# A change to a kernel

A Trainium2 kernel in Tile. Each change is traced through the code before it is run; then its result is given, and at the end why.

## The inputs

From the reference program:

~~~python
D_MODEL = 2048
BATCH = 1
SEQ = 256
DEPTH = 2
HEAD_DIM = 128
N_HEADS = D_MODEL // HEAD_DIM
BRANCH_WIDTH = N_HEADS * HEAD_DIM
DSWA_PATTERNS = ((128, 1), (512, 4), (2048, 16))
N_GROUPS = 3
DSWA_QBLOCK = 128
MOBA_BLOCK = 256
MOBA_TOPK = 3
MOBA_QCHUNK = 16
N_MIXERS = 2
N_A = (DEPTH + 1) // 2
N_B = DEPTH // 2
A_IN_WIDTH = (3 * N_GROUPS + 1) * BRANCH_WIDTH
B_IN_WIDTH = 4 * BRANCH_WIDTH
EPS = 1e-6
NEG = -1e30
kernel_name = "hybrid_dilated_moba_adaln_trunk"
_drawn_inputs = setup_inputs
def setup_inputs(seed: int = 0) -> dict:
    key = jax.random.key(seed)
    ks = jax.random.split(key, 10)
    f32 = jnp.float32
    x = jax.random.normal(ks[0], (BATCH, SEQ, D_MODEL), f32)
    c = jax.random.normal(ks[1], (BATCH, D_MODEL), f32)
    norm_w = 1.0 + 0.02 * jax.random.normal(ks[2], (DEPTH, D_MODEL), f32)
    mod_w = jax.random.normal(ks[3], (DEPTH, D_MODEL, 3 * D_MODEL), f32) * (0.5 * D_MODEL ** -0.5)
    mod_b = 0.02 * jax.random.normal(ks[4], (DEPTH, 3 * D_MODEL), f32)
    a_w_in = jax.random.normal(ks[5], (N_A, D_MODEL, A_IN_WIDTH), f32) * D_MODEL ** -0.5
    a_w_out = jax.random.normal(ks[6], (N_A, BRANCH_WIDTH, D_MODEL), f32) * BRANCH_WIDTH ** -0.5
    b_w_in = jax.random.normal(ks[7], (N_B, D_MODEL, B_IN_WIDTH), f32) * D_MODEL ** -0.5
    b_w_out = jax.random.normal(ks[8], (N_B, BRANCH_WIDTH, D_MODEL), f32) * BRANCH_WIDTH ** -0.5
    final_norm_w = 1.0 + 0.02 * jax.random.normal(ks[9], (D_MODEL,), f32)
    return {"x": x, "c": c, "norm_w": norm_w, "mod_w": mod_w, "mod_b": mod_b,
            "a_w_in": a_w_in, "a_w_out": a_w_out, "b_w_in": b_w_in, "b_w_out": b_w_out,
            "final_norm_w": final_norm_w}
def setup_inputs(seed=0):
    import zlib
    import numpy as np
    out = dict(_drawn_inputs(seed))
    spreads = {}
    factors = {'norm_w': 8.0, 'mod_b': 4.903, 'final_norm_w': 2.791}
    for name, (base, spread) in spreads.items():
        noise = np.random.default_rng([zlib.crc32(name.encode()), seed]).standard_normal(out[name].shape)
        drawn = base * np.exp(spread * noise) if base else spread * noise
        out[name] = __import__('jax').numpy.asarray(drawn.astype(out[name].dtype))
    for name, factor in factors.items():
        out[name] = (out[name] * factor).astype(out[name].dtype)
    return out
~~~

## The kernel

This version passes the check below.

~~~python
import itertools
import math
from contextlib import ExitStack
import numpy as np
import concourse.bass as bass
import concourse.tile as tile
from concourse import mybir
from concourse.masks import make_identity
from concourse._compat import with_exitstack
F32 = mybir.dt.float32
F32R = mybir.dt.float32r
AF = mybir.ActivationFunctionType
ALU = mybir.AluOpType
AX = mybir.AxisListType
P = 128
S = 256
D = 2048
KC = D // P
H = 16
DH = 128
EPS = 1e-6
SCALE = DH ** -0.5
GC = 512
NB = 4
SLOPES = [2.0 ** (-8.0 * (i + 1) / H) for i in range(H)]
MASKED = -1.0e33
def distance_masks():
    m = np.arange(P)
    def block(tq, tk, rule):
        d = tq[:, None] - tk[None, :]
        return np.where(rule(d), -d.astype(np.float32), np.float32(MASKED)).astype(np.float32)
    near = lambda d: (d >= 0) & (d <= 128)
    every = lambda n: (lambda d: (d >= 0) & (d % n == 0))
    even, odd, low, high = 2 * m, 2 * m + 1, m, m + P
    cols = [block(even, even, near), block(even, odd, near), block(even, even, every(4)), block(even, even, every(16)),
            block(odd, even, near), block(odd, odd, near)]
    cols += [block(q, k, lambda d: d >= 0) for q, k in ((low, low), (high, low), (high, high))]
    return np.ascontiguousarray(np.concatenate(cols, axis=1))
@with_exitstack
def trunk_kernel(ctx: ExitStack, tc: tile.TileContext, x, c, small_w, mod_t, weights, final_norm_w, dmask, out, laid_out):
    nc = tc.nc
    pool = lambda name, bufs, **k: ctx.enter_context(tc.tile_pool(name=name, bufs=bufs, **k))
    const = pool("const", 1)
    hpool = pool("hpool", 1)
    ypool = pool("ypool", 1)
    rawp = pool("rawp", 5)
    wp = pool("wp", NB)
    tp = pool("tp", 3)
    ptp = pool("ptp", 2)
    tmpp = pool("tmpp", 1)
    small = pool("small", 4)
    actp = pool("actp", 1)
    PS = bass.MemoryType.PSUM
    dram = pool("dram", 1, space=bass.MemoryType.DRAM)
    ps_acc = pool("ps_acc", 4, space=PS)
    ps_s = pool("ps_s", 1, space=PS)
    ps_t = pool("ps_t", 1, space=PS)
    ps_o = pool("ps_o", 1, space=PS)
    ps_y = pool("ps_y", 1, space=PS)
    ctx.enter_context(tc.manual_schedule())
    x_v = x[0].rearrange("(m a) d -> m a d", a=2)
    x_h = x[0].rearrange("(a p) d -> p a d", a=2)
    out_h = out[0].rearrange("(a p) d -> p a d", a=2)
    xnT = [ypool.tile([P, 8, S], F32, name=f"xnT{i}", tag=f"y{i}") for i in range(2)]
    xin = [ypool.tile([P, D], F32, name=f"xin{i}", tag=f"y{2 + i}") for i in range(2)]
    c_row = [actp.tile([P, 1024], F32, name=f"c{i}", tag=f"a{8 + i}") for i in range(2)]
    for i in range(2):
        nc.scalar.dma_start(c_row[i][0:1], c[:, i * 1024:(i + 1) * 1024])
    smalls = const.tile([P, 128], F32, name="smalls")
    nc.sync.dma_start(smalls, small_w)
    nwT, mbT = smalls[:, 0:2 * KC], smalls[:, 2 * KC:]
    gate = [const.tile([P, 1024], F32, name=f"gate{i}") for i in range(2)]
    dm = const.tile([P, 9 * P], F32, name="dm")
    ones = const.tile([P, P], F32, name="ones")
    nc.gpsimd.memset(ones, 1.0)
    ident = const.tile([P, P], F32, name="ident")
    make_identity(nc, ident)
    nhalf = const.tile([P, 2], F32, name="nhalf")
    nc.gpsimd.memset(nhalf, -0.5)
    cb = [const.tile([P, 512], F32, name=f"cb{i}") for i in range(4)]
    eps = const.tile([P, 1], F32, name="eps")
    nc.gpsimd.memset(eps, EPS)
    modq = const.tile([P, 96, 4], F32, name="modq")
    modc = const.tile([P, 96], F32, name="modc")
    sc0 = const.tile([P, KC], F32, name="sc0")
    abB = const.tile([P, KC], F32, name="abB")
    ssp = const.tile([P, 8], F32, name="ssp")
    ssb = const.tile([P, 2], F32, name="ssb")
    for i, (p, t) in enumerate(zip((ps_y, ps_t, ps_s, ps_o), "ytso")):
        pcb = p.tile([P, 512], F32, name="pcb", tag=t)
        nc.tensor.matmul(pcb, ones[0:1], c_row[i // 2][0:1, i % 2 * 512:(i % 2 + 1) * 512], start=True, stop=True)
        nc.scalar.activation(cb[i], pcb, AF.Silu)
    warm_ps = ps_acc.tile([P, GC], F32, name="acc", tag="acc")
    def warm(n):
        for _ in range(n):
            nc.tensor.matmul(warm_ps, ones, cb[0], start=True, stop=True, skip_group_check=True)
    slots = {}
    def slot(i, name, dtype=F32):
        if i < 12:
            return actp.tile([P, 1024], dtype, name=name, tag=f"a{i}")
        y = 2 + (i - 12) // 2
        if i % 2 == 0:
            slots[y] = ypool.tile([P, 2048], F32, name=f"ext{y}", tag=f"y{y}")
        return slots[y][:, (i % 2) * 1024:(i % 2 + 1) * 1024]
    early_raw = itertools.cycle((gate[0], gate[1], dm[:, 0:1024]))
    def mod_unit(layer, b, half):
        early = layer == 0 and b < 32 and b % 16 > 0
        raw = next(early_raw) if early else rawp.tile([P, 1024], F32, name="raw", tag="raw")
        nc.sync.dma_start(raw, mod_t[layer, b, half])
        m = 48 * layer + b
        for i in range(2):
            part, q = raw[:, i * 512:(i + 1) * 512], 2 * half + i
            nc.vector.tensor_tensor_reduce(part, part, cb[q], 1.0, 0.0 if q else mbT[:, m:m + 1],
                                           ALU.mult, ALU.add, modq[:, m, q:q + 1])
    def mod_sums(m, n, step=1):
        cols = slice(m, m + (n - 1) * step + 1, step)
        nc.vector.tensor_reduce(modc[:, cols], modq[:, cols], axis=AX.X, op=ALU.add)
    scratch = {}
    def gate_of(n):
        return gate[n // 2][:, n % 2 * 512:(n % 2 + 1) * 512]
    def gate_write(layer):
        scratch[layer] = dram.tile([KC, P], F32, name=f"gate_rows{layer}", tag=f"g{layer}")
        pt = ps_y.tile([P, 512], F32, name="pgt", tag="y")
        nc.tensor.transpose(pt[:KC, :P], modc[:, 48 * layer + 32:48 * layer + 48], ident)
        rows = small.tile([P, P], F32, name="grows", bufs=1)
        nc.scalar.activation(rows[:KC], pt[:KC, :P], AF.Copy)
        nc.gpsimd.dma_start(scratch[layer], rows[:KC])
    def gate_read(layer):
        for i in range(2):
            rows = scratch[layer][8 * i:8 * i + 8].rearrange("(o b) p -> o (b p)", o=1)
            nc.gpsimd.dma_start(gate[i], rows.to_broadcast([P, 1024]))
    def add_pieces(i0, i1, layer, part):
        for n in range(32):
            at(i0 + n * (i1 - i0) // 32, mod_unit, layer, 16 * part + n // 2, n % 2)
        if part == 2:
            at(i1 + 1, mod_sums, 48 * layer + 32, 16)
            at(i1 + 8, gate_write, layer)
            at(i1 + 10, gate_read, layer)
    def scale_b():
        mod_sums(48, 32)
        nc.vector.tensor_tensor(abB, modc[:, 64:80], nwT[:, KC:], op=ALU.mult)
    def rstd_of(ss, n):
        r = small.tile([P, 2], F32, name="rstd")
        nc.vector.tensor_scalar(r[:, :n], ss, 1.0 / D, EPS, op0=ALU.mult, op1=ALU.add)
        nc.gpsimd.tensor_tensor(r[:, :n], r[:, :n], nhalf[:, :n], op=ALU.pow)
        return r
    def split(dst, src):
        hi = dst[:, :, 0]
        nc.scalar.activation(hi, src, AF.Copy)
        nc.vector.tensor_tensor(dst[:, :, 1], src, hi.bitcast(F32), op=ALU.subtract)
    start_r = []
    def start_rstd(tt):
        ss = small.tile([P, 2], F32, name="ss0")
        sq = tmpp.tile([P, 1024], F32, name="sq", tag="tmp")
        st = small.tile([P, 1], F32, name="ss1")
        if tt == 0:
            for i in range(2):
                xi = xin[tt][:, i * 1024:(i + 1) * 1024]
                nc.vector.tensor_tensor_reduce(sq, xi, xi, 1.0, 0.0, ALU.mult, ALU.add, ss[:, i:i + 1])
            nc.vector.tensor_tensor(st, ss[:, 0:1], ss[:, 1:2], op=ALU.add)
            start_r.append(rstd_of(st, 1))
            return
        for i in range(2):
            nc.scalar.activation(sq, xin[tt][:, i * 1024:(i + 1) * 1024], AF.Square, accum_out=ss[:, i:i + 1])
            nc.scalar.activation(st, ss[:, i:i + 1], AF.Identity, scale=1.0 / D, bias=st if i else eps)
        r = small.tile([P, 2], F32, name="rstd")
        nc.gpsimd.tensor_tensor(r[:, 0:1], st, nhalf[:, 0:1], op=ALU.pow)
        start_r.append(r)
    def start_first(tt):
        xc = xin[tt][:, 0:P]
        nc.scalar.activation(xc, xc, AF.Copy, scale=start_r[tt][:, 0:1])
        if tt == 0:
            slots["first"] = ps_s.tile([P, 512], F32, name="pxt", tag="s")
        pt = slots["first"]
        nc.tensor.transpose(pt[:, tt * P:(tt + 1) * P], xc, ident)
        if tt == 1:
            nc.scalar.activation(xnT[0][:, 0], pt[:, 0:S], AF.Copy)
    def start_cols(g):
        return slice(max(4 * g, 1), 4 * g + 4)
    def start_scale(g, tt):
        k = start_cols(g)
        xc = xin[tt][:, k.start * P:k.stop * P]
        nc.gpsimd.tensor_scalar(xc, xc, start_r[tt][:, 0:1], None, op0=ALU.mult)
    def start_transpose(g, tt):
        ks = start_cols(g)
        n = ks.stop - ks.start
        pt = (ps_s, ps_o)[tt].tile([P, 512], F32, name="pxt", tag="so"[tt])
        for b in range(n):
            k = ks.start + b
            nc.tensor.transpose(pt[:, b * P:(b + 1) * P], xin[tt][:, k * P:(k + 1) * P], ident)
        nc.scalar.activation(xnT[g // 2][:, ks.start % 8:ks.start % 8 + n, tt * P:(tt + 1) * P],
                             pt[:, :n * P].rearrange("p (k t) -> p k t", k=n), AF.Copy)
    hA = hpool.tile([P, KC, 2, S], F32R, name="hA", tag="h")
    def rows_ready(k):
        mod_sums(k, 2, 16)
        sc, sh = sc0[:, k:k + 1], modc[:, k:k + 1]
        nc.vector.tensor_tensor(sc, modc[:, 16 + k:17 + k], nwT[:, k:k + 1], op=ALU.mult)
        src = xnT[k // 8][:, k % 8]
        hf = tmpp.tile([P, S], F32, name="hf", tag="tmp")
        if k:
            nc.scalar.activation(hA[:, k, 0], src, AF.Identity, scale=sc, bias=sh)
        else:
            nc.vector.tensor_scalar(hA[:, k, 0], src, sc, sh, op0=ALU.mult, op1=ALU.add)
        nc.scalar.activation(hf, src, AF.Identity, scale=sc, bias=sh)
        if k == 0:
            finish_converts(slice(0, 1))
        nc.vector.tensor_tensor(hA[:, k, 1], hf, hA[:, k, 0].bitcast(F32), op=ALU.subtract)
    def moving(ps, st, kcs, w, tts, first, last, halves=(0, 1)):
        wh, wl = w
        for tt in tts:
            for i, kc in zip(halves, kcs):
                o = ps[tt]
                hi, lo = (st(kc)[:, n, tt * P:(tt + 1) * P] for n in range(2))
                f, l = first and kc == kcs[0], last and kc == kcs[-1]
                nc.tensor.matmul(o, hi, wh[:, i], start=f, stop=False, skip_group_check=True)
                nc.tensor.matmul(o, hi, wl[:, i], start=False, stop=False, skip_group_check=True)
                nc.tensor.matmul(o, lo, wh[:, i], start=False, stop=l, skip_group_check=True)
    def stationary(ps, st, kc, w, i, first, last):
        wh, wl = w
        hi, lo = st(kc)[:, 0, :], st(kc)[:, 1, :]
        for h in range(4):
            o = ps[h // 2][:, h % 2 * S:(h % 2 + 1) * S]
            wc = slice(h * P, (h + 1) * P)
            nc.tensor.matmul(o, wh[:, i, wc], hi, start=first and h % 2 == 0, stop=False, skip_group_check=True)
            nc.tensor.matmul(o, wh[:, i, wc], lo, start=False, stop=False, skip_group_check=True)
            nc.tensor.matmul(o, wl[:, i, wc], hi, start=False, stop=last, skip_group_check=True)
    def stationary_heads(st, us, ws, hs, ps_of, low_first):
        cols = lambda h: slice(h * P, (h + 1) * P)
        parts = [(h, u, i) for h in hs for u in range(len(us)) for i in range(2)]
        def high():
            for h, u, i in parts:
                both = st(2 * us[u] + i).rearrange("p a t -> p (a t)")
                nc.tensor.matmul(ps_of(h), ws[u][0][:, i, cols(h)], both, start=us[u] == 0 and i == 0,
                                 stop=low_first and us[u] == 7 and i == 1, skip_group_check=True)
        def low():
            for h, u, i in parts:
                nc.tensor.matmul(ps_of(h)[:, 0:S], ws[u][1][:, i, cols(h)], st(2 * us[u] + i)[:, 0, :], start=False,
                                 stop=not low_first and us[u] == 7 and i == 1, skip_group_check=True)
        for f in (low, high) if low_first else (high, low):
            f()
    units, steps, tasks, first_tasks, conv = [], [], {}, {}, {}
    def add_unit(w, u, n0, hold=None, after=-1):
        return add_halves([(w, 2 * u, n0), (w, 2 * u + 1, n0)], hold, after)
    def add_halves(halves, hold=None, after=-1):
        laid_out.append(halves)
        units.append({"hold": hold, "after": after, "first": None, "last": None})
        return len(units) - 1
    def add_step(ns, pe):
        i = len(steps)
        steps.append((ns, pe))
        for n in ns if isinstance(ns, tuple) else (ns,):
            if units[n]["first"] is None:
                units[n]["first"] = i
            units[n]["last"] = i
        return i
    def at(i, f, *a):
        tasks.setdefault(i, []).append((f, a))
    def at_once(i, f, *a):
        first_tasks.setdefault(i, []).append((f, a))
    to_finish = []
    def convert(n, halves=False):
        raw = rawp.tile([P, 2, GC], F32, name="raw", tag="raw")
        nc.sync.dma_start(raw, weights[n].rearrange("p (c n) -> p c n", c=2))
        if units[n]["hold"] is None:
            wh = wp.tile([P, 2, GC], F32R, name="wh")
            wl = wp.tile([P, 2, GC], F32R, name="wl")
        else:
            wh, wl = (slot(i, "held", F32R).rearrange("p (c n) -> p c n", c=2) for i in units[n]["hold"])
        for c in [slice(0, 1), slice(1, 2)] if halves else [slice(0, 2)]:
            nc.scalar.activation(wh[:, c], raw[:, c], AF.Copy)
        to_finish.append((raw, wh, wl))
        conv[n] = (wh, wl)
    def finish_converts(c=slice(0, 2)):
        for raw, wh, wl in to_finish:
            nc.vector.tensor_tensor(wl[:, c], raw[:, c], wh[:, c].bitcast(F32), op=ALU.subtract)
        if c.stop == 2:
            to_finish.clear()
    def plan_conversions():
        ring, held, e, plan = [], {}, -1, {}
        for n, u in enumerate(units):
            if u["hold"] is None:
                free = max(u["after"], units[ring[-NB]]["last"] if len(ring) >= NB else -1)
                ring.append(n)
            else:
                free = max(u["after"], held.get(u["hold"][0], -1))
                held[u["hold"][0]] = u["last"]
            e = max(e, free, u["first"] - 8)
            plan.setdefault(e, []).append(n)
        return plan
    groups = {}
    def group_ps(key):
        if key not in groups:
            groups[key] = [ps_acc.tile([P, GC], F32, name="acc", tag="acc") for _ in range(2)]
        return groups[key]
    def head_ps(key, h):
        return groups.setdefault((key, h), None) or groups.update(
            {(key, h): ps_acc.tile([P, GC], F32, name="acc", tag="acc")}) or groups[key, h]
    act = {}
    ys = {}
    def act_of(l, j, p):
        if (l, j, p) not in act:
            act[l, j, p] = slot(slot_of(l, j, p), f"act{l}{j}{p}")
        return act[l, j, p]
    def heads_of(l, j, p):
        return act[l, j, p].rearrange("p (h t) -> p h t", h=4)
    def tokens_of(l, j, p, hh):
        return act[l, j, p].rearrange("p (a n) -> p a n", a=2)[:, :, hh * P:(hh + 1) * P]
    def y_of(l, j):
        if (l, j) not in ys:
            ys[l, j] = ypool.tile([P, 4, 2, S], F32R, name=f"y{l}{j}", tag=f"y{j}")
        return ys[l, j]
    def bias_exp(ps, dmc, slope, parts, t):
        n, w = len(parts), parts[-1].stop
        l, m, nm = (small.tile([P, 2], F32, name=i, bufs=8 if i == "l" else None) for i in ("l", "m", "nm"))
        nc.vector.scalar_tensor_tensor(t[:, :w], dmc, slope / SCALE, ps[:, :w], op0=ALU.mult, op1=ALU.add)
        for i, c in enumerate(parts):
            nc.vector.tensor_reduce(m[:, i:i + 1], t[:, c], axis=AX.X, op=ALU.max)
        nc.vector.tensor_scalar(nm[:, :n], m[:, :n], -SCALE, None, op0=ALU.mult)
        for i, c in enumerate(parts):
            nc.scalar.activation(t[:, c], t[:, c], AF.Exp, bias=nm[:, i:i + 1], scale=SCALE, accum_out=l[:, i:i + 1])
        return l
    def normalize(t, l, parts):
        n = len(parts)
        rl = small.tile([P, 2], F32, name="rl")
        nc.vector.reciprocal(rl[:, :n], l[:, :n])
        for i, c in enumerate(parts):
            nc.vector.tensor_scalar(t[:, c], t[:, c], rl[:, i:i + 1], None, op0=ALU.mult)
    def transpose_p(t, n):
        pt = ps_t.tile([P, 512], F32, name="pst", tag="t")
        for b in range(n):
            nc.tensor.transpose(pt[:, b * P:(b + 1) * P], t[:, b * P:(b + 1) * P], ident)
        pT = ptp.tile([P, 4, P], F32, name="pT")
        nc.scalar.activation(pT[:, :n], pt[:, :n * P].rearrange("p (b q) -> p b q", b=n), AF.Copy)
        return pT
    def item_a(j, hh, tt, base, offsets):
        st = {}
        head = 4 * j + hh
        tok = slice(tt * P, (tt + 1) * P)
        blocks = [(0, slice(0, S)), (1, tok), (2, tok)]
        order = blocks if tt == 0 else blocks[1:] + blocks[:1]
        parts = [slice(0, 512)]
        def s0():
            ps = ps_s.tile([P, 512], F32, name="pss", tag="s")
            n = 0
            for g, ks in order:
                w = ks.stop - ks.start
                nc.tensor.matmul(ps[:, n:n + w], heads_of("A", j, f"q{g}")[:, hh, tok],
                                 heads_of("A", j, f"k{g}")[:, hh, ks], start=True, stop=True)
                n += w
            st["t"] = tp.tile([P, 512], F32, name="t")
            st["l"] = bias_exp(ps, dm[:, 256 * tt:256 * tt + 512], SLOPES[head], parts, st["t"])
        def s1():
            normalize(st["t"], st["l"], parts)
        def s2():
            st["pT"] = transpose_p(st["t"], 4)
        def s3():
            po = ps_o.tile([P, 512], F32, name="po", tag="o")
            vs = []
            for g, ks in order:
                vs += [tokens_of("A", j, f"v{g}", hh)[:, a] for a in ((0, 1) if g == 0 else (tt,))]
            for n, vv in enumerate(vs):
                nc.tensor.matmul(po[:, 0:P], vv, st["pT"][:, n], start=n == 0, stop=n == 3)
            y = small.tile([P, S], F32, name="ysb", bufs=2)
            nc.vector.tensor_tensor(y[:, 0:P], po[:, 0:P], heads_of("A", j, "z")[:, hh, tok], op=ALU.mult)
            split(y_of("A", j)[:, hh:hh + 1, :, tt::2], y[:, None, 0:P])
        for n, f in zip(offsets, (s0, s1, s2, s3)):
            at(base + n, f)
    def item_b(j, hh, base, offsets):
        st = {}
        head = 4 * j + hh
        parts = [slice(0, P), slice(P, 3 * P)]
        def s0():
            ps = ps_s.tile([P, 512], F32, name="pss", tag="s")
            for tt, c in enumerate(parts):
                nc.tensor.matmul(ps[:, c], heads_of("B", j, "q")[:, hh, tt * P:(tt + 1) * P],
                                 heads_of("B", j, "k")[:, hh, :(tt + 1) * P], start=True, stop=True)
            st["t"] = tp.tile([P, 512], F32, name="t")
            st["l"] = bias_exp(ps, dm[:, 768:1152], SLOPES[head], parts, st["t"])
        def s1():
            normalize(st["t"], st["l"], parts)
        def s2():
            st["pT"] = transpose_p(st["t"], 3)
        def s3():
            v = tokens_of("B", j, "v", hh)
            po = ps_o.tile([P, 512], F32, name="po", tag="o")
            for tt in range(2):
                for a in range(tt + 1):
                    nc.tensor.matmul(po[:, tt * P:(tt + 1) * P], v[:, a], st["pT"][:, tt + a],
                                     start=a == 0, stop=a == tt)
            y = small.tile([P, S], F32, name="ysb", bufs=2)
            nc.vector.tensor_tensor(y, po[:, 0:S], heads_of("B", j, "z")[:, hh], op=ALU.mult)
            split(y_of("B", j)[:, hh:hh + 1], y[:, None])
        for n, f in zip(offsets, (s0, s1, s2, s3)):
            at(base + n, f)
    PARTS = ["v0", "v1", "v2", "z", "q0", "k0", "q1", "k1", "q2", "k2"]
    PARTS_B = ["v", "z", "q", "k"]
    COL = {"z": 9}
    for g in range(3):
        COL[f"q{g}"], COL[f"k{g}"], COL[f"v{g}"] = 3 * g, 3 * g + 1, 3 * g + 2
    COL_B = {"q": 0, "k": 1, "v": 2, "z": 3}
    SLOTS_A = [list(range(10)), [10, 11, 12, 13, 14, 15, 0, 1, 2, 3],
               [4, 5, 6, 7, 8, 9, 10, 11, 0, 1], [2, 3, 4, 5, 6, 7, 8, 9, 10, 11]]
    XI = [0, 1, 2, 3]
    HOLD = [(4, 5), (6, 7), (8, 9), (10, 11)]
    EARLY = 6
    def slot_of(l, j, p):
        return SLOTS_A[j][PARTS.index(p)] if l == "A" else 4 + (4 * j + PARTS_B.index(p)) % 8
    wA, wB = "a_w_in", "b_w_in"
    st_a = lambda kc: hA[:, kc]
    def product(p, key, st, n, u, first, last):
        def pe():
            moving(group_ps(key), st, (2 * u, 2 * u + 1), conv[n], (0, 1), first, last)
        return add_step(n, pe)
    def product_half(p, key, n, half, kc, first, last):
        def pe():
            if p[0] != "v":
                stationary(group_ps(key), st_a, kc, conv[n], half, first, last)
            else:
                moving(group_ps(key), st_a, (kc,), conv[n], (0, 1), first, last, (half,))
        return add_step(n, pe)
    def whole_part(l, j, p, st, w, col):
        key = (l, j, p)
        ns = [add_unit(w, u, col) for u in range(8)]
        def pe(us, hs, low_first):
            stationary_heads(st, us, [conv[ns[u]] for u in us], hs, lambda h: head_ps(key, h), low_first)
        def evac_head(h):
            ps = groups[key, h]
            dst = act_of(l, j, p)[:, h * S:(h + 1) * S]
            nc.scalar.activation(dst, ps[:, S:2 * S], AF.Copy)
            nc.vector.tensor_tensor(dst, dst, ps[:, 0:S], op=ALU.add)
            if p[0] == "z" and h == 3:
                nc.scalar.activation(act[l, j, p], act[l, j, p], AF.Silu)
        low_first = False
        for us in ((0, 1), (2,), (3,), (4,), (5,), (6, 7)):
            for hs in [(h,) for h in range(4)] if len(us) == 2 else [range(4)]:
                low_first = us[0] > 0 and not low_first
                i = add_step(tuple(ns[u] for u in us), lambda us=us, hs=hs, low_first=low_first: pe(us, hs, low_first))
                if us[-1] == 7:
                    at_once(i, evac_head, hs[0])
        return i
    def evac_visit(key, j, p, first):
        for n, ps in enumerate(groups[key]):
            dst = act_of("A", j, p)[:, n * GC:(n + 1) * GC]
            if first:
                nc.scalar.activation(dst, ps, AF.Copy)
            else:
                nc.vector.tensor_tensor(dst, dst, ps, op=ALU.add)
    def evac(l, j, p):
        for n, ps in enumerate(groups[l, j, p]):
            dst = act_of(l, j, p)[:, n * GC:(n + 1) * GC]
            nc.scalar.activation(dst, ps, AF.Silu if p[0] == "z" else AF.Copy)
    def silu_in_place(l, j, p):
        nc.scalar.activation(act[l, j, p], act[l, j, p], AF.Silu)
    first_parts = [(0, p) for p in PARTS] + [(1, p) for p in PARTS[:EARLY]]
    READY = [0]
    for n in (9, 9, 10, 11, 11) + (12,) * 10:
        READY.append(READY[-1] + n)
    done = [0] * len(first_parts)
    visits, t = [], 0
    while min(done) < KC:
        n_ready = sum(r <= t for r in READY)
        n = done.index(min(done)) if n_ready < KC else next(i for i, d in enumerate(done) if d < KC)
        k0 = done[n]
        while done[n] < KC and READY[done[n]] <= t:
            done[n] += 1
            t += 1
        visits.append((n, k0, done[n]))
    halves = [(v, n, k) for v, (n, k0, k1) in enumerate(visits) for k in range(k0, k1)]
    columns = lambda n: COL[first_parts[n][1]] * D + first_parts[n][0] * GC
    for i, (v, n, k) in enumerate(halves):
        if i % 2 == 0:
            m = add_halves([(wA, k2, columns(n2)) for _, n2, k2 in halves[i:i + 2]])
        (j, p), (_, k0, k1) = first_parts[n], visits[v]
        product_half(p, ("visit", v), m, i % 2, k, k == k0, k == k1 - 1)
        if k == k1 - 1:
            at_once(i, evac_visit, ("visit", v), j, p, k0 == 0)
            if k == KC - 1 and p == "z":
                at(i + 1, silu_in_place, "A", j, p)
            if (j, p) == (0, PARTS[-1]) and k == KC - 1:
                first_group_end = i
    for k in range(1, KC):
        i0, i1 = READY[k - 1], READY[k]
        for n in range(4):
            at(max(0, i1 - 4 - (3 - n) * (i1 - i0) // 4), mod_unit, 0, (16 if n < 2 else 0) + k, n % 2)
        at(i1 - 3, rows_ready, k)
    for i in range(6):
        at(4 + 3 * (i // 2) + i % 2, start_transpose, 1 + i // 2, i % 2)
    for tt in range(2):
        at(2, start_transpose, 0, tt)
    for j in range(1, 4):
        i0 = len(steps)
        for i in range(8):
            base = first_group_end + 2 + 3 * i if j == 1 else i0 + 1 + 2 * i
            item_a(j - 1, i // 2, i % 2, base, (0, 3, 5, 8) if j == 1 else (0, 1, 3, 5))
        for n, p in enumerate(PARTS[EARLY:] if j == 1 else PARTS):
            if p[0] != "v":
                whole_part("A", j, p, st_a, wA, COL[p] * D + j * GC)
                continue
            for u in range(8):
                m = add_unit(wA, u, COL[p] * D + j * GC)
                i = product(p, ("A", j, p), st_a, m, u, u == 0, u == 7)
            at_once(i, evac, "A", j, p)
    at(READY[-1] + 2, lambda: nc.sync.dma_start(dm, dmask))
    span = (len(halves), len(steps) - 12)
    for n, (layer, part) in enumerate(((0, 2), (1, 0), (1, 1))):
        add_pieces(*(span[0] + (n + k) * (span[1] - span[0]) // 3 for k in range(2)), layer, part)
    at(len(steps) - 8, scale_b)
    def out_steps(l, w, epilogue, hold):
        st = lambda kc: ys[l, kc // 4][:, kc % 4]
        def step(g, u, n=None, tts=(0, 1)):
            n = add_unit(w, u, g * GC) if n is None else n
            def pe():
                moving(group_ps(("o", l, g)), st, (2 * u, 2 * u + 1), conv[n], tts, u == 0, u == 7)
            return add_step(n, pe)
        b0 = len(steps)
        for g in range(2):
            for u in range(6):
                step(g, u)
        for u in (6, 7):
            for g in range(2):
                i = step(g, u)
                if u == 7:
                    at_once(i, epilogue, g, (0, 1))
        for u in range(8):
            i = step(2, u)
        at_once(i, epilogue, 2, (0, 1))
        b1 = len(steps) + 2
        both = 0 if hold else 4
        for u in range(both):
            step(3, u)
        ns = {u: add_unit(w, u, 3 * GC, HOLD[u] if hold and u < 4 else None, b0 + 12 if hold else -1) for u in range(both, 8)}
        for u in range(both, 8):
            mid = step(3, u, ns[u], (0,))
        for tt in range(2):
            at(b1, sums_before, tt)
        at_once(mid, epilogue, 3, (0,))
        for u in range(both, 8):
            i = step(3, u, ns[u], (1,))
        at_once(i, epilogue, 3, (1,))
        return b0, mid, i
    X = {}
    def load_x(g):
        X[g] = slot(XI[g], f"x{g}").rearrange("p (a n) -> p a n", a=2)
        nc.gpsimd.dma_start(X[g], x_h[:, :, g * GC:(g + 1) * GC])
    def epilogue(l):
        def f(g, tts):
            ps = groups["o", l, g]
            tmp = tmpp.tile([P, 2, GC], F32, name="tmp", tag="tmp")
            for tt in tts:
                nc.vector.tensor_tensor(tmp[:, tt], ps[tt], gate_of(g), op=ALU.mult)
            for tt in tts:
                nc.vector.tensor_tensor(X[g][:, tt], X[g][:, tt], tmp[:, tt], op=ALU.add)
                s = ssp[:, tt * 4 + g:tt * 4 + g + 1]
                if g < 3:
                    nc.scalar.activation(tmp[:, tt], X[g][:, tt], AF.Square, accum_out=s)
                else:
                    nc.vector.tensor_tensor_reduce(tmp[:, tt], X[g][:, tt], X[g][:, tt], 1.0 / D, ssb[:, tt:tt + 1],
                                                   ALU.mult, ALU.add, s)
        return f
    def sums_before(tt):
        st = small.tile([P, 1], F32, name="ss1")
        nc.vector.tensor_reduce(st, ssp[:, tt * 4:tt * 4 + 3], axis=AX.X, op=ALU.add)
        nc.vector.tensor_scalar(ssb[:, tt:tt + 1], st, 1.0 / D, EPS, op0=ALU.mult, op1=ALU.add)
    def total_rstd(tt):
        r = small.tile([P, 2], F32, name="rstd")
        nc.gpsimd.tensor_tensor(r[:, 0:1], ssp[:, tt * 4 + 3:tt * 4 + 4], nhalf[:, 0:1], op=ALU.pow)
        return r
    b0, mid, last = out_steps("A", "a_w_out", epilogue("A"), True)
    for i in range(8):
        item_a(3, i // 2, i % 2, b0 + i, (0, 1, 2, 4))
    at(b0 - 10, load_x, 0)
    at(b0 - 10, load_x, 1)
    at(b0 + 12, load_x, 2)
    at(b0 + 12, load_x, 3)
    hB_box = []
    rB, hfB = {}, {}
    def norm_b(tt):
        r = total_rstd(tt)
        rB[tt] = small.tile([P, P], F32, name="diag", bufs=2)
        nc.vector.tensor_scalar(rB[tt], ident, r[:, 0:1], None, op0=ALU.mult)
    def norm_transpose(tt, g):
        if not hB_box:
            hB_box.append(hpool.tile([P, KC, 2, S], F32R, name="hB", tag="h"))
        pt = (ps_s, ps_o, ps_t, ps_y)[g].tile([P, 512], F32, name="pxt", tag="soty"[g])
        for b in range(4):
            nc.tensor.matmul(pt[:, b * P:(b + 1) * P], X[g][:, tt, b * P:(b + 1) * P], rB[tt], start=True, stop=True)
        hf = tp.tile([P, 4, P], F32, name="t")
        n = 4 if tt == 0 and g < 2 else 3 - g % 2
        hs = tmpp.tile([P, 2, P], F32, name="hs", tag="tmp") if n < 4 else hf
        for b in range(4):
            k = 4 * g + b
            src, a, s = pt[:, b * P:(b + 1) * P], abB[:, k:k + 1], modc[:, 48 + k:49 + k]
            if b < n:
                nc.vector.tensor_scalar(hf[:, b], src, a, s, op0=ALU.mult, op1=ALU.add)
            else:
                nc.scalar.activation(hs[:, b - n], src, AF.Identity, scale=a, bias=s)
        hfB[tt, g] = (n, hf[:, :n], hs[:, :4 - n])
    def norm_split(tt, g):
        n, hf, hs = hfB[tt, g]
        split(hB_box[0][:, 4 * g:4 * g + n, :, tt * P:(tt + 1) * P], hf)
        if n < 4:
            split(hB_box[0][:, 4 * g + n:4 * g + 4, :, tt * P:(tt + 1) * P], hs)
    late_low = range(last - 2, last)
    for tt, i in enumerate((mid, last)):
        at_once(i, norm_b, tt)
        for g, n in enumerate((3, 5, 9, 11) if tt == 0 else (4, 5, 6, 8)):
            at_once(i + n, norm_transpose, tt, g)
            at(i + n, norm_split, tt, g)
    st_b = lambda kc: hB_box[0][:, kc]
    for j in range(4):
        i0 = len(steps)
        if j:
            for i in range(4):
                item_b(j - 1, i, i0 + 1 + 4 * i, (0, 1, 3, 5))
        for p in PARTS_B:
            col = COL_B[p] * D + j * GC
            if j == 0 and p == "v":
                ns = [add_unit(wB, u, col, HOLD[u] if u < 4 else None)
                      for u in range(8)]
                for tt in range(2):
                    for u, n in enumerate(ns):
                        def pe(n=n, u=u, tt=tt, key=("B", j, p)):
                            moving(group_ps(key), st_b, (2 * u, 2 * u + 1), conv[n], (tt,), u == 0, u == 7)
                        i = add_step(n, pe)
            elif p != "v":
                i = whole_part("B", j, p, st_b, wB, col)
                continue
            else:
                for u in range(8):
                    i = product(p, ("B", j, p), st_b, add_unit(wB, u, col), u, u == 0, u == 7)
            at_once(i, evac, "B", j, p)
        if j == 1:
            add_pieces(i0, i0 + 64, 1, 2)
    b0, mid, last = out_steps("B", "b_w_out", epilogue("B"), False)
    for i in range(4):
        item_b(3, i, b0 + 2 * i, (0, 1, 2, 4))
    fw = []
    def load_fw():
        for i in range(2):
            fw.append(slot(4 + i, f"fw{i}"))
            nc.gpsimd.dma_start(fw[i], final_norm_w[None, i * 1024:(i + 1) * 1024].to_broadcast([P, 1024]))
    at(b0, load_fw)
    def times_fw(g, tt):
        f = fw[g // 2][:, (g % 2) * GC:(g % 2 + 1) * GC]
        nc.vector.tensor_tensor(X[g][:, tt], X[g][:, tt], f, op=ALU.mult)
    def finish(tt):
        r = total_rstd(tt)
        times_fw(3, tt)
        for g in range(4):
            o = X[g][:, tt]
            if g == 1:
                nc.scalar.activation(o, o, AF.Copy, scale=r[:, 0:1])
            else:
                nc.vector.tensor_scalar(o, o, r[:, 0:1], None, op0=ALU.mult)
            (nc.scalar if g % 2 else nc.sync).dma_start(out_h[:, tt, g * GC:(g + 1) * GC], o)
    for n in range(6):
        at(mid - 5 + n, times_fw, n // 2, n % 2)
    at_once(mid, finish, 0)
    at_once(last, finish, 1)
    plan = plan_conversions()
    for tt in range(2):
        nc.sync.dma_start(xin[tt], x_v[:, tt])
    start_rstd(0)
    start_first(0)
    warm(2)
    for l in range(2):
        m1 = mbT[:, 48 * l + 16:48 * l + 32]
        nc.vector.tensor_scalar(m1, m1, 1.0, None, op0=ALU.add)
    for n in range(4):
        mod_unit(0, 16 if n < 2 else 0, n % 2)
    start_rstd(1)
    start_first(1)
    warm(1)
    for g in range(4):
        for tt in range(2):
            start_scale(g, tt)
    early = plan.pop(-1)
    convert(early[0], True)
    rows_ready(0)
    finish_converts(slice(1, 2))
    for n in early[1:]:
        convert(n)
        finish_converts()
    for i, (n, pe) in enumerate(steps):
        pe()
        for f, a in first_tasks.get(i, []):
            f(*a)
        if i not in late_low:
            finish_converts()
        for m in plan.get(i, []):
            convert(m)
        for f, a in tasks.get(i, []):
            f(*a)
_OUTS = [((1, S, D), "float32")]
def kernel(**inputs):
    import numpy as _np
    import concourse.bacc as _bacc
    import concourse.tile as _tile
    from concourse import mybir as _mybir
    from concourse.bass_utils import run_bass_kernel_spmd as _run
    nc = _bacc.Bacc("TRN2", target_bir_lowering=False, num_devices=1)
    arrays, args, laid_out = {}, [], []
    f32 = lambda a: _np.ascontiguousarray(a, dtype=_np.float32)
    n_units = sum(inputs[n].size for n in ("a_w_in", "a_w_out", "b_w_in", "b_w_out")) // (2 * P * GC)
    by_columns = lambda a: a.reshape(-1, P).T
    given = {
        "x": f32(inputs["x"]), "c": f32(inputs["c"]),
        "small_w": f32(_np.concatenate([by_columns(inputs["norm_w"]), by_columns(inputs["mod_b"])], axis=1)),
        "mod_t": f32(inputs["mod_w"].transpose(0, 2, 1).reshape(2, 48, P, 2, 1024).transpose(0, 1, 3, 2, 4)),
        "weights": _np.empty((n_units, P, 2 * GC), _np.float32),
        "final_norm_w": f32(inputs["final_norm_w"]), "dmask": distance_masks(),
    }
    for name, a in given.items():
        arrays[f"in_{name}_dram"] = a
        args.append(nc.dram_tensor(f"in_{name}_dram", a.shape, _mybir.dt.from_np(a.dtype), kind="ExternalInput").ap())
    for i, (shape, dtype) in enumerate(_OUTS):
        dt = _mybir.dt.from_np(_np.dtype(dtype))
        args.append(nc.dram_tensor(f"out_{i}_dram", shape, dt, kind="ExternalOutput").ap())
    with _tile.TileContext(nc) as tc:
        trunk_kernel(tc, *args, laid_out)
    assert len(laid_out) == n_units
    for n, halves in enumerate(laid_out):
        for i, (w, kc, n0) in enumerate(halves):
            given["weights"][n, :, i * GC:(i + 1) * GC] = inputs[w][0, kc * P:(kc + 1) * P, n0:n0 + GC]
    r = _run(nc, [arrays], core_ids=[0])
    return r.results[0]["out_0_dram"]
~~~

## The check

Each version is built for the chip and then run in the instruction-level simulator with its race detector on. The run must end, and the outputs must be finite and agree with the reference within bounds. A version can fail by a data race, a semaphore race, a deadlock, NaN or inf, wrong values, a read of memory that it has not written, or a refusal by the build. The simulator fills memory that was never written with NaN and refuses most reads of bytes that still belong to an earlier tile. Tile gives a tile its slot at its first write; tiles of one tag take their slots in the order in which the code first writes them, while other ready work may be reordered; a deadlock over slots is found when the kernel is built.

## Change 1, to the kernel above

~~~diff
--- before.py
+++ after.py
@@ -453,7 +453,7 @@
         nc.scalar.activation(act[l, j, p], act[l, j, p], AF.Silu)
     first_parts = [(0, p) for p in PARTS] + [(1, p) for p in PARTS[:EARLY]]
     READY = [0]
-    for n in (9, 9, 10, 11, 11) + (12,) * 10:
+    for n in (10, 10, 11) + (12,) * 12:
         READY.append(READY[-1] + n)
     done = [0] * len(first_parts)
     visits, t = [], 0
~~~

### Trace

1. One hunk: the gaps that build `READY` go from (9, 9, 10, 11, 11, 12 x 10) to (10, 10, 11, 12 x 12). It touches `visits`, `halves`, `first_group_end`, the steps of `mod_unit` and `rows_ready`, the `dm` load and the tags `acc`, `raw`, `tmp`. No shape or operand changes.

2. Old READY: 0, 9, 18, 28, 39, 50, 62, ..., 170. New: 0, 10, 20, 31, 43, 55, ..., READY[k] = 31 + 12(k-3), READY[15] = 175. Both tuples have 15 entries, so `READY[done[n]]` stays in range.

3. Visits by hand, 16 parts. t=0..9: parts 0-9 take k0 only; at t=10 row 1 is ready, but part 9 stopped at t=10? Its loop tests `READY[1] <= t` after `t += 1`, with t=10, so part 9 also takes k1 at t=10, and t=11. Parts 10-13 take k0,k1 up to t=19. Part 14 takes k0 (t=19), k1 (20), k2 (21), t=22. Part 15 takes k0-k2, t=25. Part 0 takes k1,k2, part 1 likewise, t=29. Part 2 takes k1, k2, then k3 at t=31.

4. Can the loop stall? It stalls if the least advanced part needs a row that is not ready. Before row k+1 is ready, 16(k+1) halves are available against READY[k+1]: 16>10, 32>20, 48>31, 64>43, up to 240>175. The minimum part is therefore always runnable, and the total stays 256 halves, so later step numbers keep their values.

5. Is `hA[:, k]` written before its first read? `at(i1 - 3, rows_ready, k)` runs after step READY[k]-3; half index equals t, and row k is first used at t >= READY[k]. The four `mod_unit` steps are `i1 - 4 - (3 - n) * (i1 - i0) // 4`. k=1: 6-7 clipped to 0, then 1, 4, 6; `rows_ready` at 7. k=3 (gap 11): 19, 22, 25, 27; rows at 28. k=15 (gap 12): 162, 165, 168, 171; rows at 172. All four `modq` columns precede `mod_sums`.

6. `rows_ready(k)` reads `xnT`. `start_transpose` runs at step 2 (k1-3), 4-5 (k4-7), 7-8, 10-11. Row 1 reads at 7, row 4 at 40, row 8 at 88: written first in every case.

7. Parts 10-15 (j=1) use slots 10-15. `slot` for 12 and 14 allocates `ext2`, `ext3` on tags y2, y3, which `xin` holds with one buffer. Part 12 (j=1, v2, slot 12): k0 at t=15, k1 at 16, first evac at step 16. Part 14: evac at 21. The last `xin` reads are the transposes at steps 10 and 11, earlier in program order, so no cycle forms. Slots 13 and 15 are created after 12 and 14 (steps 18, 24), so `slots[y]` exists.

8. Slots 8, 9 share tags with `c_row`, read only in the prologue. Parts 8 and 9 evac at steps 8 and 10.

9. PSUM `acc`, 4 slots, two tiles a visit. `at_once(i, evac_visit, ...)` follows the visit's last half, whatever its length. Each visit's first half carries `start`: `moving` gives `f = first and kc == kcs[0]` per tile; `stationary` sets it at even h. The Trainium skill, PSUM — Partial Sum Buffer, states that a first matmul clears the bank's bits, so odd h overwrites its columns. `first` is `k == k0`, independent of READY.

10. Weight units pair `halves[i:i + 2]`, each with its own row and column, read through `i % 2`. Pairs straddling visits, such as t=10,11, are covered. Unit m lives in steps 2m, 2m+1, so `plan_conversions` is unchanged.

11. `dm` load at `READY[-1] + 2` = 177. The last use of `dm[:, 0:1024]` as raw is at step 171 or before. The first mask read is `item_a` s0 at `first_group_end + 2`. The loop switches to in-order completion once `n_ready` = 16, t >= 175; the visit crossing may take k15 at 175 at the earliest. `first_group_end` needs parts 0-9 all complete, each taking k15 at t >= 175, part 9 last among them: at least 184, so s0 at 186 or later, after 177.

12. Does the j=0 attention finish before its slots are reused? At t about 175, 81 halves remain, about 5 a part (parts near k=11). Parts 0-9 take about 50, so `first_group_end` is near 225-230; before, 86 remained and it was near 224. The last item: base+21, s0 reads q, k at about 251-253, s3 at base+29, about 256-261.

13. Reusers: j=1 q1, k1, q2, k2 take slots 0-3 (j=0's v0, v1, v2, z), read by s3. `whole_part` q1 starts at 256: four steps for (0,1), four singles, then (6,7) at 264-267; first `evac_head` at 264. The last s3 is surely ahead of it at step 263 or earlier: `first_group_end` <= 232. Parts 10-15 finish after it, one possibly earlier if it crosses 175. The bound needs 23 halves left after part 9. Round-robin by minimum keeps parts close; at the switch the mean is about 11, deficit about 5 each, so six parts owe about 30, five about 25 with 6 spent before. That gives about 225-231. An exact count was not run; the margin is small in the crossing case only.

14. j=2 items begin at i0+1 = 256+48+1, beyond all j=1-phase tasks. The `z` Silu runs right after part 3 completes, before part 9.

15. Weighing: the change moves times only. The riskiest access is the last `s3` reading slot 0 before `evac_head` of q1 at step 264; `base = first_group_end + 2 + 3 * i` with the estimate of step 13 keeps it ahead. A slot deadlock is the residual risk. A pass is expected.

Verdict before the run: it passes the check (chance of passing: 88 in 100).

### Result

The version deadlocked.

~~~text
DeadlockException: Deadlock detected!
Tile actA1q1_4463 (needed by I-4464, InstActivation from kernel.py::429) is waiting for a slot of tag 'a0' of pool 'actp' (bufs=1); all of that tag's slots are held by actA0v0_247.
Tile raw_4578 (needed by I-4579, InstDMACopy from kernel.py::263) is waiting for a slot of tag 'raw' (without tag= or offset=, a tile's tag is its name) of pool 'rawp' (bufs=5); all of that tag's slots are held by raw_4446, raw_4503, raw_4517, raw_4522, raw_4556.
If the tiles on a line above must be live at the same time, raise bufs= for their tag or give some of them another tag.
  line 719, in kernel: with _tile.TileContext(nc) as tc:
~~~

## Trying a fix

The first line says `actA1q1`, first written in `evac_head`, waits for tag `a0`, held by `actA0v0`. Recounting `visits`: part 11 ends at t=165, part 12 at 173, and part 13, picked before `READY[15]` = 175, runs `k` 7 to 15 until t=182. Parts 0-9 then have 105 halves done and owe 55, so `first_group_end` is 236, not step 13's 225-231. The last `base` is 238+21=259 and its `s3`, which reads `actA0v0`, falls at 267; q1's first `evac_head` is at 264. The new gaps set this off. The `raw` line is likely a consequence. The repair can put the last `s3` at 263 or earlier; tightening the item spacing keeps the new gaps.

~~~diff
--- before.py
+++ after.py
@@ -491,5 +491,5 @@
         i0 = len(steps)
         for i in range(8):
-            base = first_group_end + 2 + 3 * i if j == 1 else i0 + 1 + 2 * i
+            base = first_group_end + 2 + 2 * i if j == 1 else i0 + 1 + 2 * i
             item_a(j - 1, i // 2, i % 2, base, (0, 3, 5, 8) if j == 1 else (0, 1, 3, 5))
         for n, p in enumerate(PARTS[EARLY:] if j == 1 else PARTS):
~~~

The last item starts at 252 and its `s3` runs at 260, four steps before `evac_head` at 264. The closer spacing fits the rings: item i leaves its `t` at 2i+5 and the third after it allocates at 2i+6; its `pT` is read at 2i+8 and the second after it allocates at 2i+9. `l` has eight buffers for eight items. Slots 1-3 are reused later still. A second fault behind the deadlock is the remaining risk, and a small one. Chance of passing: 93 in 100.

The patched version passed the check.

The run confirms that the tighter spacing cures the deadlock: the last `s3` at 260 precedes `evac_head` at 264, and the `raw` line went with it. The new gaps stay; given up is one step of spacing between the items of the first group. The patched version was not run on a chip. `base` still hangs on `first_group_end`, which no line bounds against the start of q1, so another `READY` could reopen the fault.

## Why change 1 failed

Tag `a0` has one buffer, since `actp` is `pool("actp", 1)`, so q1's first write must wait for every reader of v0. `at_once` places that write before the same step's `tasks`. The likely cycle, which the message does not name: the last `s3` needs `pT` from the scalar copy in `transpose_p`, written at step 264 after `evac_head`. Before the change `first_group_end` was 215 and the last `s3` ran at 246.

On a chip. The build stops while the instructions are being ordered, so no program exists and nothing reaches a chip.

The trace in hindsight. Step 13 found the right pair and a sufficient bound, "`first_group_end` <= 232", then closed on "That gives about 225-231. An exact count was not run". It assumed "Round-robin by minimum keeps parts close". The printed loop shows otherwise: a visit continues `while done[n] < KC and READY[done[n]] <= t`, so each visited part catches up to the newest row, and the counts spread from 8 to 16.

At t=182 parts 10-15 owe 2, 1, 1, 0, 8 and 7 halves. That is 19 against the 23 that the bound required.

Step 12 is also false: in-order completion starts at 182, not "about 175"; the value before the change was 215, not "near 224"; the last `s0` is at 259 and the last `s3` at 267. Step 15 named the slot deadlock as residual and ranked an estimate above it. The patched version left the gaps alone and moved the items instead.

To carry over. When a change alters constants that feed a scheduling loop, and a derived step decides whether the last reader of a one-slot tag comes before the next tile's first write, run the loop to the end with exact counts. An estimate within a few steps of the bound does not close the check.
